# A change to a kernel

A Trainium2 kernel in Tile. Each change is traced through the code before it is run; then its result is given, and at the end why.

## The inputs

From the reference program:

~~~python
D_MODEL = 1024
BATCH = 1
SEQ = 256
DEPTH = 2
GRID_W = 64
CTX_LEN = 256
N_EVEN = (DEPTH + 1) // 2
N_ODD = DEPTH // 2
HEAD_DIM = 64
BLK = 128
A_HEADS = 4
A_DIM = 128
A_WIDTH = A_HEADS * A_DIM
A_CHUNK = 64
B_HEADS = 8
B_KV = 2
B_WIN = 128
C_HEADS = 8
C_KV = 2
D_HEADS = 8
NA_ROWS = 8
NA_COLS = 16
MIX_WIDTH = A_WIDTH + B_HEADS * HEAD_DIM
D_FF = 2816
ROPE_THETA = 10000.0
EPS = 1e-6
NEG = -1e30
EVEN_SPLITS = (A_WIDTH, A_WIDTH, A_WIDTH, A_WIDTH, 4 * A_HEADS, B_HEADS * HEAD_DIM, B_KV * HEAD_DIM, B_KV * HEAD_DIM)
ODD_SPLITS = (C_HEADS * HEAD_DIM, C_KV * HEAD_DIM, C_KV * HEAD_DIM, D_HEADS * HEAD_DIM, D_HEADS * HEAD_DIM, D_HEADS * HEAD_DIM)
EVEN_COLS = sum(EVEN_SPLITS)
ODD_COLS = sum(ODD_SPLITS)
f32 = jnp.float32
PLE_DIM = 256
BLOCK = 128
N_MIXERS = 3
LN_EPS = 1e-5
DEEPNORM_ALPHA = (2 * DEPTH) ** 0.25
DEEPNORM_BETA = (8 * DEPTH) ** -0.25
A_GROUPS = ((128, 1), (512, 4), (2048, 16))
A_HEADS_2 = D_MODEL // HEAD_DIM
B_KV_HEADS = 2
C_N_SEL = 16
def setup_inputs(seed=0):
    out = dict(first_inputs(seed))
    for name, value in second_inputs(seed + 1).items():
        if name != "x":
            out[name + "_2"] = value
    return out
def setup_inputs(seed=0):
    import zlib
    import numpy as np
    out = dict(_drawn_inputs(seed))
    spreads = {}
    factors = {'ada_b': 2.951,
     'norm_g': 8.0,
     'ffn_conv_b': 8.0,
     'mlstm_head_g': 8.0,
     'swa_qk_g': 8.0,
     'swa_sink': 8.0,
     'gqa_qk_g': 8.0,
     'na_qk_g': 8.0,
     'na_rpb': 8.0,
     'b_sinks_2': 8.0}
    for name, (base, spread) in spreads.items():
        noise = np.random.default_rng([zlib.crc32(name.encode()), seed]).standard_normal(out[name].shape)
        drawn = base * np.exp(spread * noise) if base else spread * noise
        out[name] = jnp.asarray(drawn.astype(out[name].dtype))
    for name, factor in factors.items():
        out[name] = (out[name] * factor).astype(out[name].dtype)
    return out
~~~

## The kernel

This version passes the check below. Parts that the changes do not touch are left out, as marked.

~~~python
from contextlib import ExitStack
import numpy as np
import concourse.bacc as _bacc
import concourse.bass as bass
import concourse.tile as _tile
from concourse import mybir
from concourse._compat import with_exitstack
F32 = mybir.dt.float32
F32R = mybir.dt.float32r
BF16 = mybir.dt.bfloat16
AF = mybir.ActivationFunctionType
ALU = mybir.AluOpType
# ... lines 13 to 22 left out
FPARTS = ((0, 4), (4, 4), (8, 4), (12, 4), (16, 4), (20, 2))
C_ADAB = 0
C_NG = C_ADAB + 96
C_CW = C_NG + 32
C_CB = C_CW + 264
# ... lines 28 to 46 left out
T_PS = 2688
T_NC = 2816
T_NS = 2944
T_NAM = 3072
T_RF = 3136
T_RB = 3648
T_MF = 4160
T_MB = 4672
T_SW1 = 5184
T_SW2 = 5312
# ... lines 57 to 62 stand in the diff
    i = np.arange(128)
    t[:, T_ID:T_ID + 128] = np.eye(128)
    t[:, T_J:T_J + 128] = np.eye(128)[::-1]
    t[:, T_TRIF:T_TRIF + 512] = np.tile(np.where(i[:, None] <= i[None, :], 0, NEG), (1, 4))
    t[:, T_TRIB:T_TRIB + 512] = np.tile(np.where(i[:, None] >= i[None, :], 0, NEG), (1, 4))
    tok = np.arange(256)
    f32 = np.float32
    freq = f32(10000.0) ** (-np.arange(0, 32, 2, dtype=f32) / f32(32))
    ar = (tok // 64).astype(f32)[:, None] * freq[None]
    ac = (tok % 64).astype(f32)[:, None] * freq[None]
    ang = np.concatenate([ar, ar, ac, ac], -1)
# ... lines 74 to 84 left out
    for b in range(2):
        s = slice(128 * b, 128 * b + 128)
        m = np.concatenate([g0[s], g1[s][:, s], g2[s][:, s]], -1)
# ... lines 88 to 90 left out
    cn = np.concatenate([np.cos(an), np.cos(an)], -1)
    sn = np.concatenate([-np.sin(an), np.sin(an)], -1)
# ... lines 93 to 113 left out
def _plan():
    p = []
    def cols(name, c0, cn=256, k0=0, kn=8, kind="g", at=0):
        p.append((kind, name, k0, kn, c0, cn, at))
    def ada(l, j, c):
        cols(("ada_w", l), 1024 * j + 256 * c, kind=("a", l, j, c))
    def adas(l, js):
        return [(l, j, c) for j in js for c in range(4)]
# ... lines 122 to 134 left out
    def ffn(l):
        for i, fp in enumerate(FPARTS):
            up(l, *fp)
            if i:
                down(l, *FPARTS[i - 1])
        down(l, *FPARTS[-1])
    def spread(extra, start, tail=0, skip=0):
        q = list(extra)
        body = p[start:]
        del p[start:]
        for i, x in enumerate(body):
            p.append(x)
            if i >= skip and len(q) > tail:
                ada(*q.pop(0))
        while q:
            ada(*q.pop(0))
# ... lines 151 to 158 left out
    n = len(p)
    for c0 in (2576, 2064, 2320, 0, 256, 1024, 1280):
        cols(e, c0, at=0 if c0 < 1024 else W_N)
    spread(adas(0, (2, 4)), n)
    n = len(p)
    cols(e, 1536)
    cols(e, 1792)
    wout(0, 1)
    wout(0, 0)
# ... lines 168 to 186 stand in the diff
            for s in range(3):
                cols(a, 3072 * g + 1024 * s + 256 * hg, at=W_N)
        cols(a, 9216 + 256 * hg, at=W_T)
    for half in range(2):
        for n in range(2):
            cols(("a_w_out_2", 0), 512 * n, 512, 4 * half, 4, at=W_T)
    cols(("ple_w_proj_2", 0), 0, 1024, 0, 2, at=W_T)
    for n in range(4):
        cols(("ple_w_gate_2", 0), 256 * n, at=W_T)
    b = ("b_w_in_2", 0)
    cols(b, 1024, at=W_N)
# ... lines 198 to 205 left out
        cols(("ple_w_gate_2", 1), 256 * n, at=W_T)
    return p
def _subs(kn, cn):
    if kn == 8:
        return [(4 * i, 4, 0, cn) for i in range(2)]
    return [(0, kn, cn // 2 * i, cn // 2) for i in range(2)]
class _Pipe:
    def __init__(self):
        self.pending, self.live = [], []
# ... lines 215 to 220 stand in the diff
        for d in self.later:
            d[0] -= cost
        while self.later and self.later[0][0] <= 0:
            self.later.pop(0)[1]()
    def flush(self):
        while self.later:
            self.later.pop(0)[1]()
    def add(self, stages, early=False):
        if not self.pending and not self.live:
            self.credit = 0.0
        self.pending.append((early, stages))
    def slot(self):
        for u in list(self.live):
            u.pop(0)()
            if not u:
                self.live.remove(u)
        if self.pending:
            early, u = self.pending.pop(0)
            if not early:
                self.flush()
# ... lines 241 to 246 stand in the diff
        if self.credit >= self.pace:
            self.credit = min(self.credit - self.pace, self.pace)
            self.slot()
    def settle(self, pending, total):
        while len(self.pending) > pending or len(self.pending) + len(self.live) > total:
            self.slot()
    def drain(self):
        self.settle(0, 0)
class _Rows:
    def __init__(self, pool):
        self.pool = pool
    def tile(self, shape, dt=F32, **kw):
        es = 2 if dt is BF16 else 4
        n = int(np.prod(shape[1:]))
        t = self.pool.tile([128, -(-n * es // 512) * 512 // es], dt, **kw)
        v = t[0:shape[0], 0:n]
        if len(shape) == 3:
            v = v.rearrange("p (a b) -> p a b", a=shape[1])
        elif len(shape) == 4:
            v = v.rearrange("p (a b c) -> p a b c", a=shape[1], b=shape[2])
        elif len(shape) == 5:
            v = v.rearrange("p (a b c d) -> p a b c d", a=shape[1], b=shape[2], c=shape[3])
        return v
class _K:
    def __init__(self, ctx, tc, aps, out, stop=None, dbg=None):
        self.ctx, self.tc, self.nc = ctx, tc, tc.nc
        self.aps, self.out = aps, out
# ... lines 274 to 276 left out
        pool = lambda n, b, **kw: ctx.enter_context(tc.tile_pool(name=n, bufs=b, **kw))
# ... lines 278 to 281 left out
        self.raw_p = rows("raw", 2)
        self.wp = rows("whl", 4)
        self.wx = None
        self.pool_lo = 0
# ... lines 286 to 288 left out
        self.pipe = _Pipe()
# ... lines 290 to 300 left out
    def nm(self, s):
        self.n += 1
        return f"{s}_{self.n}"
    def psum(self, tag, shape, bufs=None):
        kw = {} if bufs is None else {"bufs": bufs}
        n = int(np.prod(shape[1:]))
        t = self.ps.tile([128, 512], F32, tag=tag, name=self.nm(tag), **kw)
# ... lines 308 to 324 left out
    def e(self, *shape):
        n = int(np.prod(shape))
        v = self.tm.tile([128, 512], F32, tag="e", name=self.nm("e"))[:, 0:n]
        if len(shape) == 2:
            v = v.rearrange("p (a b) -> p a b", a=shape[0])
        elif len(shape) == 3:
            v = v.rearrange("p (a b c) -> p a b c", a=shape[0], b=shape[1])
        elif len(shape) == 4:
            v = v.rearrange("p (a b c d) -> p a b c d", a=shape[0], b=shape[1], c=shape[2])
        return v
    def ptile(self, tag):
        return self.ap.tile([128, 512], F32, tag=tag, name=self.nm(tag))
    def small(self, shape, tag):
        return self.sm.tile(list(shape), F32, tag=tag, name=self.nm(tag))
    def wraw(self):
        t = self.raw_p.tile([128, 2048], F32, tag="raw", name=self.nm("raw"))
        self.nc.sync.dma_start(t, self.aps["w"][self.wi])
        self.wi += 1
        return t
    def split(self, raw, kn, cn, at=0):
# ... lines 345 to 347 left out
        hi = p.tile([128, 1152], F32R, tag="hi", name=self.nm("whi"))[:, at:at + 1024]
        lo = p.tile([128, 1152], F32R, tag="lo", name=self.nm("wlo"))[:, at:at + 1024]
        nc.scalar.copy(hi, raw)
        if self.pool_lo and self.ws % self.pool_lo == 0:
            nc.gpsimd.tensor_tensor(lo, raw, hi.bitcast(F32), op=ALU.subtract)
        else:
            nc.vector.tensor_sub(lo, raw, hi.bitcast(F32))
        return tuple(t.rearrange("p (k c) -> p k c", k=kn) for t in (hi, lo))
    def prefetch(self, n):
        while len(self.ready) < n and self.wi < len(self.plan):
            kind, name, k0, kn, c0, cn, at = self.plan[self.wi]
            raw = self.wraw()
            if kind != "g":
                self.ready.append((kind, raw.rearrange("p (k c) -> p k c", k=kn)))
                continue
            W = []
            for x, (a, ka, b, cb) in enumerate(_subs(kn, cn)):
                W.append(self.split(raw[:, 1024 * x:1024 * x + 1024], ka, cb, at) + (a, ka, b, cb))
            self.ready.append((kind, W))
    def w(self):
        while True:
            self.prefetch(1)
            kind, W = self.ready.pop(0)
# ... lines 371 to 374 left out
    def flush_ada(self):
        while True:
            self.prefetch(1)
            if not self.ready or self.ready[0][0] == "g":
                self.pipe.flush()
                return
            kind, W = self.ready.pop(0)
# ... lines 382 to 391 left out
    def gemm_t(self, W, X, n, evac, k0=0, parts=None, hooks=()):
        sl = lambda m: slice(128 * m, 128 * m + 128)
        parts = parts or [(0, n)]
        if W[0][2] != W[1][2]:
            ms = W[0][5] // 128
            accs = [self.pg(128, n) for _ in range(ms)]
            for i, (a, b) in enumerate(parts):
                Xp = [t[:, :, a:b] for t in X]
                for x in range(2):
                    for m in range(ms):
                        self.mm_t(accs[m][:, a:b], W[x], sl(m), Xp, k0, x == 0, x == 1)
                        self.pipe.advance(3 * W[x][3] * (b - a))
                        if x and i == len(parts) - 1:
                            evac(m, accs[m])
                        self.pipe.tick(3 * W[x][3] * (b - a))
        else:
            hooks = list(hooks)
            for i, (a, b) in enumerate(parts):
                Xp = [t[:, :, a:b] for t in X]
                for x in range(2):
                    for m in range(W[x][5] // 128):
                        acc = self.pg(128, n)
                        self.mm_t(acc[:, a:b], W[x], sl(m), Xp, k0, True, True)
                        self.pipe.advance(3 * W[x][3] * (b - a))
# ... lines 416 to 419 left out
                        if hooks and i == len(parts) - 1:
                            hooks.pop(0)()
                        self.pipe.tick(3 * W[x][3] * (b - a))
            for h in hooks:
                h()
    def gemm_n(self, W, X, tb, out):
        nc = self.nc
        s = slice(tb * 128, tb * 128 + 128)
# ... lines 428 to 434 left out
        self.pipe.advance(24 * out.shape[-1])
        self.pipe.tick(24 * out.shape[-1])
    def constants(self):
        nc, cst = self.nc, self.cst
        a = self.aps
# ... lines 440 to 443 left out
        self.cols = cst.tile([128, C_N], F32, name="cols")
# ... lines 445 to 449 left out
        nc.scalar.activation(th, ct, AF.Tanh, scale=0.5)
        nc.vector.tensor_scalar(th, th, 0.5, 0.5, op0=ALU.mult, op1=ALU.add)
# ... lines 452 to 459 left out
        self.side = dict(l0=(0, 0, 1, 0), l1=(0, 0, 1, 0), a=(0, 0, 1, 0), b=(0, 0, 0, 0))
        self.to_act, self.rope_pool, self.lo_pool, self.norm_pool = self.side["l0"]
        self.H = [cst.tile([128, KD, 512], F32R, name=f"H{i}") for i in range(2)]
        self.rows = cst.tile([128, R_N], F32, name="rows")
        self.mod = [cst.tile([128, 6, 2, 8], F32, name=f"mod{l}") for l in range(2)]
# ... lines 465 to 472 left out
    def ada(self, kind, raw, now=False):
        nc = self.nc
        _, l, j, c = kind
        acc = self.po(128, 256) if now else self.pg(128, 256)
        for k in range(KD):
            g = 32 * (k % 4)
            nc.tensor.matmul(acc[g:g + 32], self.sc[:, k, :], raw[:, k], start=(k < 4), stop=(k >= 4))
        self.pipe.tick(2048)
# ... lines 481 to 485 left out
        def fin():
# ... lines 487 to 490 left out
            nc.vector.tensor_reduce(red, tp.rearrange("p q (g m) -> p q m g", g=4)[:, :, 0:2, :], axis=AX.X, op=ALU.add)
            o = self.mod[l][:, j, :, 2 * c:2 * c + 2].rearrange("p t q -> p q t")
            a0 = C_ADAB + 48 * l + 8 * j + 2 * c
            nc.vector.tensor_tensor(o, red, self.cols[:, a0:a0 + 2].unsqueeze(2).to_broadcast([128, 2, 2]), op=ALU.add)
            if j in (1, 4):
                g = C_NG + 16 * l + 8 * (j // 3) + 2 * c
                nc.vector.scalar_tensor_tensor(o, o, 1.0, self.cols[:, g:g + 2].unsqueeze(2).to_broadcast([128, 2, 2]),
                                               op0=ALU.add, op1=ALU.mult)
        if now:
# ... lines 500 to 505 stand in the diff
        acc, n, k = st
        sq = acc if k == 0 else self.e(n)
        if square:
            self.nc.scalar.activation(sq, src, AF.Square)
        elif k == 0:
            self.nc.vector.tensor_copy(sq, src)
        else:
            sq = src
        if k:
# ... lines 515 to 554 left out
    def modulate(self, l, w, segs, H, bc, h0=0, ks=range(KD)):
# ... lines 556 to 558 left out
        for k in ks:
# ... lines 560 to 562 left out
            for a, b, t in segs:
                sl = slice(a - t0, b - t0)
                A = self.mod[l][:, 3 * w + 1, t, k:k + 1]
                B = self.mod[l][:, 3 * w, t, k:k + 1]
                nc.scalar.activation(H[0][:, k, h0 + a - t0:h0 + b - t0], xr[:, sl], AF.Identity, bias=B, scale=A)
                nc.gpsimd.tensor_scalar(fu[:, sl], xr[:, sl], A, B, op0=ALU.mult, op1=ALU.add)
            nc.vector.tensor_sub(H[1][:, k, h0:h0 + n], fu, H[0][:, k, h0:h0 + n].bitcast(F32))
    def hilo(self, hi, lo, src, scale=None, pool=False):
        nc = self.nc
        if scale is None:
# ... lines 573 to 577 left out
        else:
            nc.scalar.activation(hi, src, AF.Copy if isinstance(scale, float) else AF.Identity, scale=scale)
            nc.vector.scalar_tensor_tensor(lo, src, scale, hi.bitcast(F32), op0=ALU.mult, op1=ALU.subtract)
    def dump(self, name, src, parts=None):
        if name in self.dbg:
            for sl, src in parts or [(slice(None), src)]:
                self.nc.sync.dma_start(self.dbg[name][:, sl], src)
def _mlstm_gates(K, hp, pool, dp, g):
    nc = K.nc
    gb = K.cols[:, C_GB:C_GB + 1]
    ws = [K.ptile("P") for _ in range(3)] + [K.ptile("PT") for _ in range(3)]
# ... lines 589 to 591 left out
    rst = [K.e(512) for _ in range(2)]
# ... lines 593 to 595 left out
    nc.vector.scalar_tensor_tensor(e1, f, -1.0, f, op0=ALU.mult, op1=ALU.max)
    nc.scalar.activation(e1, e1, AF.Exp, scale=-1.0)
    nc.scalar.activation(e1, e1, AF.Ln, bias=1.0)
    nc.vector.scalar_tensor_tensor(lf, f, 0.0, e1, op0=ALU.min, op1=ALU.subtract)
    for x, (of, ob) in enumerate(((T_RF, T_RB), (T_MF, T_MB))):
        nc.sync.dma_start(rst[x][0:32], K.tab_d[0:32, of:of + 512])
        nc.sync.dma_start(rst[x][32:36], K.tab_d[32:36, ob:ob + 512])
    a, b = slice(0, 32), slice(32, 36)
    nc.vector.tensor_tensor_scan(F[a], rst[0][a], lf[a], 0.0, ALU.mult, ALU.add)
    nc.vector.tensor_tensor_scan(F[b, ::-1], rst[0][b, ::-1], lf[b, ::-1], 0.0, ALU.mult, ALU.add)
# ... lines 606 to 621 left out
    nc.scalar.activation(fl, fl, AF.Exp, scale=-1.0)
# ... lines 623 to 634 left out
    cols = pool.tile([128, 14, 36], F32, name="mcols")
# ... lines 636 to 643 left out
    K.pipe.defer(40000, turn)
# ... lines 645 to 647 left out
class _Head:
    def __init__(self, K, pool, h, st, qT, kT, vN, tri):
        self.K, self.pool, self.h, self.st = K, pool, h, st
        self.qT, self.kT, self.vN, self.tri = qT, kT, vN, tri
        self.W, self.offs = [], []
    def rows(self):
        K = self.K
        self.m = []
        for d in range(2):
            r = self.h + 32 * d
            m = self.pool.tile([128, 512], F32, tag="mrow", name=K.nm("mrow"), bufs=4)
            K.nc.scalar.dma_start(m, self.st["Md"][r:r + 1, :].to_broadcast([128, 512]))
            self.m.append(m)
    def weights(self):
        K, nc, st = self.K, self.K.nc, self.st
        v = lambda t: t.rearrange("p (b s) -> p b s", b=4)
        for d in range(2):
# ... lines 665 to 668 left out
            pos = {blk: p for p, blk in enumerate(st["order"][d])}
            Wt = self.pool.tile([128, 1280], F32, tag="wt", name=K.nm("wt"), bufs=4)
            off = {}
            n = 0
            for i in range(4):
                for j in range(4):
# ... lines 675 to 678 left out
                    src, sg = (md, 1.0) if i == j else (m, -1.0)
                    nc.scalar.activation(Wt[:, n:n + 128], src[:, 128 * j:128 * j + 128], AF.Exp,
                                         bias=st["cols"][:, c, r:r + 1], scale=sg)
                    n += 128
            self.W.append(Wt)
            self.offs.append(off)
    def scores(self, i):
        K, nc, h = self.K, self.K.nc, self.h
# ... lines 687 to 689 left out
        for d in range(2):
            runs = []
            for j in range(4):
# ... lines 693 to 696 left out
                else:
                    runs.append([j, j + 1])
# ... lines 699 to 702 left out
    def out(self, j):
        K, nc, h, st = self.K, self.K.nc, self.h, self.st
        if j == 0:
            self.hn = self.pool.tile([128, 4, 128], F32, tag="hn", name=K.nm("hn"), bufs=2)
# ... lines 707 to 709 left out
        for d in range(2):
            iis = [i for i in range(4) if (i, j) in self.offs[d]]
            for x, i in enumerate(iis):
# ... lines 713 to 716 left out
        nc.vector.scalar_tensor_tensor(dn, o[:, :, 128], -1.0, st["cols"][:, 10 + j, h:h + 33:32], op0=ALU.mult,
# ... lines 718 to 721 left out
        nc.scalar.activation(hn[:, j], o[:, 0, 0:128], AF.Identity, scale=rc[:, 0:1])
        nc.vector.scalar_tensor_tensor(hn[:, j], o[:, 1, 0:128], rc[:, 1:2], hn[:, j], op0=ALU.mult, op1=ALU.add)
        junk = self.pool.tile([128, 128], F32, tag="junk", name=K.nm("junk"), bufs=2)
        nc.scalar.activation(junk, hn[:, j], AF.Square, accum_out=self.ssq[:, j:j + 1])
    def norm(self):
        K, nc = self.K, self.K.nc
        ms = K.small([128, 4], "hms")
        nc.vector.tensor_scalar(ms, self.ssq, 1.0 / 128.0, EPS, op0=ALU.mult, op1=ALU.add)
# ... lines 730 to 732 left out
    def turn(self, ta):
        K, nc, h = self.K, self.K.nc, self.h
# ... lines 735 to 737 left out
        nc.vector.scalar_tensor_tensor(self.qT[:, h], ta[:, h], 1.0, hT, op0=ALU.add, op1=ALU.mult)
def _heads(K, hd, gate, mixb, mul, segs):
    nc = K.nc
    def step(acc, W, s, X, k, first, last):
        hi, lo = W[0:2]
        nc.tensor.matmul(acc, hi[:, k % 4, s], X[0][:, k], start=first, stop=False)
        nc.tensor.matmul(acc, hi[:, k % 4, s], X[1][:, k], start=False, stop=False)
        nc.tensor.matmul(acc, lo[:, k % 4, s], X[0][:, k], start=False, stop=last)
        K.pipe.advance(1536)
    def filler():
        for c in range(2):
            W = K.w()
# ... lines 750 to 756 left out
        for c in range(2):
            W = K.w()
# ... lines 759 to 772 left out
        for _ in range(n):
# ... lines 774 to 810 left out
def _score(K, out, q, k, stop=True):
    K.nc.tensor.matmul(out, q[0], k[0], start=True, stop=False)
    K.nc.tensor.matmul(out, q[1], k[1], start=False, stop=stop)
def _rms8(K, ps, n, mul=None):
# ... lines 815 to 842 left out
def _attn_pair(K, nk, q, k, vv, ocol, post=None, scale=None, nscale=None, nsink=None, sink=None, masks=None, bias=None,
               idm=None, ident=None, early=False):
# ... lines 845 to 899 left out
def _unit(K, probs, kb, vv, ocol, ident, post, early=False):
# ... lines 901 to 918 left out
                u["T"].append(K.ptile("PT")[:, 0:128 * kb].rearrange("p (b q) -> p b q", b=kb))
# ... lines 920 to 923 left out
                    nc.vector.tensor_copy(u["T"][e], tp)
# ... lines 925 to 930 left out
                nc.tensor.matmul(o[64 * e:64 * e + 64], vv(e, b), u["T"][e][:, b], start=(b == 0), stop=(b == kb - 1))
# ... lines 932 to 936 left out
        self.K, self.shape, self.t = K, shape, None
# ... lines 938 to 941 left out
def _begin(K, H, segs, kT):
    nc, tc = K.nc, K.tc
    main = K.raw_p
    with tc.tile_pool(name="raw0", bufs=5, reuse_waits="tile") as rp:
        rp = _Rows(rp)
        def load():
            kind = K.plan[K.wi][0]
            K.raw_p = rp
            raw = K.wraw()
            K.raw_p = main
            return kind, raw.rearrange("p (k c) -> p k c", k=KD)
        A = [load(), load()]
        raw = [K.wraw()]
        gr = main.tile([128, 2048], F32, tag="raw", name="agw")[:, 0:1024]
        nc.sync.dma_start(gr, K.aps["agw"])
        A += [load() for _ in range(3)]
        bc = rp.tile([128, 512], F32, tag="bc0", name="bc0", bufs=1)
        K.rstd(segs, bc)
        W = {}
        def split(i, x):
            W[i, x] = K.split(raw[i][:, 1024 * x:1024 * x + 1024], 4, 256)
        split(0, 0), split(0, 1)
        gw = [rp.tile([128, 1024], F32R, tag=f"gw{i}", name=f"gw{i}", bufs=1) for i in range(2)]
        K.hilo(gw[0], gw[1], gr)
        gw = [t.rearrange("p (k c) -> p k c", k=KD) for t in gw]
        acc = [K.pg(128, 512) for _ in range(3)] + [K.pscore(128, 512)]
# ... lines 968 to 972 left out
        for c in range(5):
            if c < 4:
                for _ in range(2):
                    K.ada(*A.pop(0), True)
                if c == 0:
                    A.append(load())
                    raw.append(K.wraw())
                if c < 2:
                    A.append(load())
                K.modulate(0, 0, segs, H, bc, 0, (2 * c, 2 * c + 1))
                if c == 1:
                    split(1, 0)
# ... lines 985 to 987 left out
            for x in range(2):
                for m in range(2):
                    hi, lo = W[(c - 1) // 2, x]
                    s = slice(128 * m, 128 * m + 128)
                    for k in ks:
                        mm(acc[2 * x + m], hi[:, k % 4, s], lo[:, k % 4, s], k)
                if c == 2 and x == 0:
                    split(1, 1)
# ... lines 996 to 999 left out
        for m in range(4):
            nc.scalar.activation(kT[:, m], acc[m], AF.Copy, scale=128.0 ** -0.5)
    return ga
def _layer0(K):
    nc, tc = K.nc, K.tc
    cols, rows = K.cols, K.rows
    segs = ((0, 256, 1), (256, 512, 0))
    with tc.tile_pool(name="h0", bufs=1, reuse_waits="tile") as hp, ExitStack() as es:
        hp = _Rows(hp)
        H = K.H
        pool = _Rows(es.enter_context(tc.tile_pool(name="l0", bufs=1, reuse_waits="tile")))
        dp = es.enter_context(tc.tile_pool(name="md", bufs=1, space=bass.MemoryType.DRAM))
        kT = pool.tile([128, 4, 512], F32R, tag="kT", name="kT").bitcast(F32)
        ga = _begin(K, H, segs, kT)
        nc.sync.dma_start(rows, K.aps["rows"].partition_broadcast(128))
# ... lines 1015 to 1019 left out
        with tc.tile_pool(name="att0", bufs=4, reuse_waits="tile") as ap, tc.tile_pool(name="swa", bufs=1, reuse_waits="tile") as sp:
# ... lines 1021 to 1030 left out
            nc.vector.tensor_scalar(nsink, rows[:, R_SINK:R_SINK + 8], -1.0, None, op0=ALU.mult)
            def swa(q, pr, t, o):
                kvh = pr // 2
                h2 = slice(2 * pr, 2 * pr + 2)
# ... lines 1035 to 1038 left out
                _attn_pair(K, nk, [[q["T"][e][:, pr, 128 * t:128 * t + 128]] * 2 for e in range(2)],
# ... lines 1040 to 1048 left out
            K.pipe.pace = 7000
# ... lines 1050 to 1060 left out
            W = K.w()
            values(0, W, 0)
            values(0, W, 1)
            K.pipe.drain()
        with tc.tile_pool(name="mls", bufs=1, reuse_waits="tile") as mp:
# ... lines 1066 to 1073 left out
            nc.vector.tensor_scalar(hg2, cols[:, C_HG:C_HG + 4], 0.5, None, op0=ALU.mult)
# ... lines 1075 to 1079 left out
            W = K.w()
# ... lines 1081 to 1088 left out
            if K.stop == "mix0":
                for x in range(2):
                    K.dump("mix0" + "l" * x, None, [(slice(0, 4), mixa[x].bitcast(F32)),
                                                    (slice(4, 8), mixb[x].bitcast(F32))])
# ... lines 1093 to 1100 left out
def _ple_proj(K, pool, l):
# ... lines 1102 to 1104 left out
    nc.sync.dma_start(pr, K.aps["p"][l])
# ... lines 1106 to 1108 left out
    K.gemm_t(K.w(), (ph, pl), 256, lambda m, g: nc.scalar.activation(pp[:, m], g, AF.Copy, scale=0.5))
    return pp
def _wout(K, l, mix, segs, k0=0, parts=None, st=None, hooks=()):
    nc = K.nc
    t0 = segs[0][0]
    def evac(m, g, lo=0, hi=512):
        for a, b, t in segs:
# ... lines 1116 to 1118 left out
            nc.vector.scalar_tensor_tensor(x, g[:, a - t0:b - t0], K.mod[l][:, 2, t, m:m + 1], x, op0=ALU.mult,
# ... lines 1120 to 1125 left out
def _ffn(K, l, segs, st, nxt=None):
    nc, tc, cols = K.nc, K.tc, K.cols
    t0, n = segs[0][0], segs[-1][1] - segs[0][0]
    ns = n // 256
    with tc.tile_pool(name=f"f{l}", bufs=1, reuse_waits="tile") as pool, tc.tile_pool(name=f"fw{l}", bufs=3, reuse_waits="tile") as wx:
        pool, wx = _Rows(pool), _Rows(wx)
        H = [h[:, :, t0:t0 + n] for h in K.H]
        split = len(segs) > 1
# ... lines 1134 to 1137 left out
        cb = cols[:, C_CB + 44 * l:C_CB + 44 * l + 44]
        nc.vector.tensor_scalar(hw[:, 0:3], cw[:, :, 22:44], 0.5, None, op0=ALU.mult)
        nc.vector.tensor_scalar(hw[:, 3], cb[:, 22:44], 0.5, None, op0=ALU.mult)
        def conv(g, w0, w1, w2, b):
            y = K.e(n)
            nc.scalar.activation(y, g, AF.Identity, bias=b, scale=w1)
            yv = y.rearrange("p (s t) -> p s t", s=ns)
            gv = g.rearrange("p (s t) -> p s t", s=ns)
            nc.vector.scalar_tensor_tensor(yv[:, :, 1:], gv[:, :, :-1], w0, yv[:, :, 1:], op0=ALU.mult, op1=ALU.add)
            nc.vector.scalar_tensor_tensor(yv[:, :, :-1], gv[:, :, 1:], w2, yv[:, :, :-1], op0=ALU.mult, op1=ALU.add)
            return y
        parts = {}
        K.wx = wx
        def glu(f, Gh, Gl, fi, gate, val):
            th = K.e(n)
            nc.scalar.activation(th, gate, AF.Tanh, scale=0.5)
            nc.vector.scalar_tensor_tensor(gate, th, 1.0, gate, op0=ALU.add, op1=ALU.mult)
            nc.vector.tensor_mul(val, gate, val)
            K.hilo(Gh[:, fi], Gl[:, fi], val)
        def up(i):
            f0, fn = FPARTS[i]
            G = pool.tile([128, 2, 4, n], F32R, tag="G", name=K.nm("G"), bufs=2)
            parts[i] = (G[:, 0], G[:, 1])
            for s in range(fn // 2):
                gates = {}
                def eg(m, g):
                    f = f0 + 2 * s + m
                    gates[m] = conv(g, cw[:, 0, f:f + 1], cw[:, 1, f:f + 1], cw[:, 2, f:f + 1], cb[:, f:f + 1])
# ... lines 1166 to 1169 left out
                first = ((256, 512), (0, 256)) if split and i == 0 and s == 0 else None
                K.gemm_t(K.w(), H, n, eg, 0, first)
                K.gemm_t(K.w(), H, n, ev)
        def down(i, st=None):
            fn = FPARTS[i][1]
            def evac(m, g, lo=0, hi=512):
                for a, b, t in segs:
                    if a - t0 < lo or b - t0 > hi:
                        continue
                    x = K.xt[:, m, a:b]
                    nc.vector.scalar_tensor_tensor(x, g[:, a - t0:b - t0], K.mod[l][:, 5, t, m:m + 1], x,
                                                   op0=ALU.mult, op1=ALU.add)
                    if st:
                        K.stat_add(st[t], x)
            cuts = ((256, 512), (0, 256)) if split and fn < 4 else None
            for c in range(2 if fn == 4 else 1):
# ... lines 1186 to 1195 stand in the diff
        down(len(FPARTS) - 1, nst)
        K.lookahead = 1
        K.wx = None
        K.flush_ada()
    K.dump(f"x{l}", K.xt)
    return nst
def _kv_gqa(K, pool, W, H, g, cs, sn, order):
    nc = K.nc
    C, S = _gain_tables(K, pool, g, cs, sn, K.nm("kg"))
    v = pool.tile([128, 4, 128], F32, name=K.nm("v"))
    kt = pool.tile([128, 2048], F32R, tag="kT2", name=K.nm("kT2"))
    kT = [kt[:, 1024 * i:1024 * i + 1024].rearrange("p (h k) -> p h k", h=2) for i in range(2)]
    rk = pool.tile([128, 2, 4], F32, name=K.nm("rk"))
    for t in order:
# ... lines 1210 to 1233 left out
        def turn(t, out):
# ... lines 1235 to 1238 left out
            sl = slice(256 * t, 256 * t + 256)
            K.hilo(kT[0][:, :, sl], kT[1][:, :, sl], tp.rearrange("p h b q -> p h (b q)"))
        K.pipe.defer(14000, lambda t=t, out=out: turn(t, out))
    return dict(kT=kT, v=v)
def _q_gqa(K, pool, H, g, cs, sn, tbs, half=None):
    nc = K.nc
    C, S = _gain_tables(K, pool, g, cs, sn, K.nm("qg"))
    r = pool.tile([128, 4, 8], F32, name=K.nm("qr"))
    nr = pool.tile([128, 4, 8], F32, name=K.nm("qnr"))
    nt = 128 * (tbs[-1] + 2 - tbs[0])
    T = [pool.tile([128, 4, nt], F32R, name=K.nm("qT2")) for _ in range(2)]
    q = dict(T=T, r=r, nr=nr)
    for c in range(2):
        W = K.w()
        for t0 in tbs:
# ... lines 1254 to 1259 left out
            hs = slice(4 * c, 4 * c + 4)
# ... lines 1261 to 1263 left out
            nc.gpsimd.tensor_scalar(nr[:, t0:t0 + 2, hs], rv, -1.0, 0.0, op0=ALU.mult, op1=ALU.add)
# ... lines 1265 to 1277 left out
            K.pipe.defer(14000, lambda d=[x[:, 2 * c:2 * c + 2, o:o + 256] for x in T], q=qe: _tpose_stack(
# ... lines 1279 to 1281 left out
def _layer1(K, st):
# ... lines 1283 to 1285 left out
    K.pool_lo = K.plo["l1"]
    K.to_act, K.rope_pool, K.lo_pool, K.norm_pool = K.side["l1"]
    with tc.tile_pool(name="l1", bufs=1, reuse_waits="tile") as pool, \
            tc.tile_pool(name="att1", bufs=3, reuse_waits="tile") as ap:
        pool, ap = _Rows(pool), _Rows(ap)
        K.ap = ap
# ... lines 1292 to 1298 left out
        rp = K.aps["rpb"]
        def load_bias(t):
            nb = pool.tile([128, 2048], F32R, tag="nab" if t == 0 else "kT2", name=K.nm("nab")).bitcast(F32)
# ... lines 1302 to 1313 left out
        def gqa(q, pr, t, o):
            kvh = pr // 2
            h2 = slice(2 * pr, 2 * pr + 2)
            _attn_pair(K, 512, [[q["T"][e][:, pr, 128 * t:128 * t + 128]] * 2 for e in range(2)],
# ... lines 1318 to 1321 left out
        def gqa_out(pr, o):
            K.hilo(mix[0][:, pr], mix[1][:, pr], o)
            if pr == 3:
                nb.append(load_bias(1))
# ... lines 1326 to 1330 left out
        K.pipe.pace = 12000
# ... lines 1332 to 1336 left out
        def na(pr, t):
            o = _Out(K, 128, 1, 128)
            sl = slice(128 - 128 * t, 256 - 128 * t)
# ... lines 1340 to 1344 left out
        for kind, c in ((0, 0), (2, 0), (1, 0), (0, 1), (2, 1), (1, 1)):
            W = K.w()
            for t in ((0, 1) if kind < 2 else (1,)):
# ... lines 1348 to 1359 left out
                if kind == 0:
# ... lines 1361 to 1364 left out
                    K.pipe.defer(14000, lambda d=[y[:, 2 * c:2 * c + 2, 256 * t:256 * t + 256] for y in kT], x=x:
# ... lines 1366 to 1368 left out
                def wr(o, hs):
                    for z in range(2):
                        nc.vector.tensor_tensor(o[:, :, :, z], p4[:, :, hs],
                                                r4[:, :, hs].unsqueeze(3).to_broadcast([128, 2, 2, 64]),
                                                op=ALU.mult)
                _stack_k(K, [y[:, 4 * c:4 * c + 4] for y in qT], wr, J)
            if kind == 1:
# ... lines 1376 to 1378 left out
                K.pipe.pace = 9000
        K.pipe.settle(8, 8)
        K.pipe.pace = 4000
        _wout(K, 1, mix, lat)
        K.pipe.drain()
# ... lines 1384 to 1389 left out
    K.pool_lo = K.plo["f1"]
    _ffn(K, 1, lat, st)
def _stack_k(K, dst, write, perm=None):
# ... lines 1393 to 1400 left out
    for y in range(2):
        x = K.e(2, 2, 2, 64)
        write(x, slice(2 * y, 2 * y + 2))
        K.pipe.defer(14000, lambda y=y, x=x: turn(y, x))
def _wout_ln(K, mix, y, pool, n):
    nc = K.nc
    mean = K.cmean[:, 0:1].to_broadcast([128, 128])
    acc = [K.stat(256) for _ in range(2)]
    cb = pool.tile([128, 256], F32, name=f"lnc{n}")
# ... lines 1410 to 1412 left out
    def shift():
# ... lines 1414 to 1416 left out
        nc.scalar.activation(cb, bc, AF.Copy, scale=4.0)
        for k in (4, 5, 6, 7, 0, 1):
            nc.vector.tensor_sub(y[:, k], y[:, k], cb)
        add(0)
        add(1)
    def evac(m, g):
        nc.vector.tensor_add(y[:, m], y[:, m], g)
        if m == 1:
            K.pipe.defer(2000, shift)
        if m == 3:
            K.pipe.flush()
        if m in (2, 3):
            pre.append(m)
# ... lines 1430 to 1455 left out
    nc, cols = K.nc, K.cols
# ... lines 1457 to 1466 left out
        nc.scalar.activation(th, g, AF.Tanh, scale=0.5)
# ... lines 1468 to 1471 left out
def _rope2(K, ps, C, S, parts=False):
# ... lines 1473 to 1493 left out
        nc.vector.tensor_scalar(q, t, scale, None, op0=ALU.mult)
# ... lines 1495 to 1509 left out
def _silu2(K, W, H, dst):
    nc = K.nc
    def evac(m, g):
        th = K.e(256)
        nc.scalar.activation(th, g, AF.Tanh, scale=0.5)
        nc.vector.scalar_tensor_tensor(dst[:, m], th, 1.0, g, op0=ALU.add, op1=ALU.mult)
# ... lines 1516 to 1519 left out
    K.hilo(hi, lo, y, pool=K.lo_pool)
def _wout2(K, mix, x, half):
    nc = K.nc
    def evac(m, g):
        if half == 0:
            nc.vector.scalar_tensor_tensor(x[:, m], x[:, m], ALPHA, g, op0=ALU.mult, op1=ALU.add)
# ... lines 1526 to 1529 left out
def _block2a(K):
    nc, tc = K.nc, K.tc
    K.pool_lo = K.plo["a"]
    K.to_act, K.rope_pool, K.lo_pool, K.norm_pool = K.side["a"]
    with tc.tile_pool(name="a2", bufs=1, reuse_waits="tile") as pool, tc.tile_pool(name="aw", bufs=2, reuse_waits="tile") as wx, ExitStack() as es:
        pool, wx = _Rows(pool), _Rows(wx)
        K.wx = wx
        qp = _Rows(es.enter_context(tc.tile_pool(name="a2q", bufs=2, reuse_waits="tile")))
        K.ap = _Rows(es.enter_context(tc.tile_pool(name="att2", bufs=3, reuse_waits="tile")))
        xp = pool.tile([128, KD, 256], F32, name="xp")
        H = [h[:, :, 0:256] for h in K.H]
        for k in range(KD):
            src = K.xt[:, k, 256:512].rearrange("p (c b a) -> p a b c", a=4, b=4)
            nc.gpsimd.tensor_scalar(xp[:, k].rearrange("p (a b c) -> p a b c", a=4, b=4), src, 1.0, 0.0,
                                    op0=ALU.mult, op1=ALU.add)
            K.hilo(H[0][:, k], H[1][:, k], xp[:, k])
        (cq, ck), (sq, sk) = _tables2(K, qp, T_PC, T_PS, -0.125, "pt")
        mk = K.table(T_MA, 1024, qp, "mka", bufs=1).rearrange("p (b n) -> p b n", b=2)
        zs = pool.tile([128, KD, 256], F32, name="zsa")
        mx = [h[:, :, 256:512] for h in K.H]
        def gemms(hg):
            qT = [qp.tile([128, 2, 256], F32, tag=f"qTa{i}", name=K.nm("qTa"), bufs=1) for i in range(2)]
            kT = [qp.tile([128, 2, 256], F32, tag=f"kTa{i}", name=K.nm("kTa"), bufs=1) for i in range(2)]
            qS = [qp.tile([128, 2, 256], F32R, tag=f"qS{i}", name=K.nm("qS")) for i in range(2)]
            kS = [qp.tile([128, 4, 256], F32R, tag=f"kS{i}", name=K.nm("kS")) for i in range(2)]
            v = [qp.tile([128, 2, 256], F32, tag=f"va{i}", name=K.nm("va"), bufs=1 if i else 2) for i in range(3)]
            for g in range(3):
                for s in range(3):
                    if g == 1:
                        K.pipe.settle(0, 0 if s == 2 else 4)
                    W = K.w()
# ... lines 1561 to 1563 left out
                    if s == 2:
                        nc.scalar.activation(v[g], ps, AF.Copy, scale=0.5)
                    else:
                        q, q2 = _rope2(K, ps, cq if s == 0 else ck, sq if s == 0 else sk, g == 0 and s == 1)
                        if g:
                            K.pipe.defer(14000, lambda d=(qT if s == 0 else kT)[g - 1], q=q: _tpose4(K, d, q))
# ... lines 1570 to 1574 left out
                        else:
                            K.pipe.defer(14000, lambda q=q: _tpose_stack(K, qS, q))
            _silu2(K, K.w(), H, zs[:, 2 * hg:2 * hg + 2])
            return qT, kT, qS, kS, v
        def unit(hg, pr, t, o, qT, kT, qS, kS, v):
            ts = slice(128 * t, 128 * t + 128)
            def probs():
                P = [K.ptile("P") for _ in range(2)]
# ... lines 1583 to 1585 left out
                for e in range(2):
                    S = K.pscore(128, 512)
                    r = slice(64 * e, 64 * e + 64)
# ... lines 1589 to 1594 left out
                    nc.scalar.activation(P[e], Sm, AF.Exp, bias=nb[:, e:e + 1], scale=-1.0,
# ... lines 1596 to 1610 left out
        K.pipe.pace = 10000
# ... lines 1612 to 1614 left out
        K.pipe.drain()
        es.close()
        K.wx = None
        pool2 = _Rows(es.enter_context(tc.tile_pool(name="a2b", bufs=1, reuse_waits="tile")))
# ... lines 1619 to 1624 left out
def _block2b(K):
    nc, tc, rows = K.nc, K.tc, K.rows
    K.pool_lo = K.plo["b"]
    K.to_act, K.rope_pool, K.lo_pool, K.norm_pool = K.side["b"]
    with tc.tile_pool(name="b2", bufs=1, reuse_waits="tile") as pool, tc.tile_pool(name="b2q", bufs=2, reuse_waits="tile") as qp, \
            tc.tile_pool(name="att3", bufs=4, reuse_waits="tile") as ap, tc.tile_pool(name="bw", bufs=2, reuse_waits="tile") as wx:
        pool, qp, ap, wx = _Rows(pool), _Rows(qp), _Rows(ap), _Rows(wx)
        K.ap = ap
        K.wx = wx
# ... lines 1634 to 1643 left out
        nc.vector.tensor_scalar(nsink, rows[:, R_BSINK:R_BSINK + 16], -1.0, None, op0=ALU.mult)
        zs = pool.tile([128, KD, 256], F32, name="zsb")
        mx = [h[:, :, 0:256] for h in K.H]
        W = K.w()
# ... lines 1648 to 1651 left out
        nc.scalar.activation(v, ps[:, :, 128:256], AF.Copy, scale=0.5)
# ... lines 1653 to 1669 left out
        def gemms(hg):
            K.pipe.settle(4, 4)
            ps = K.pg(128, 2, 256)
            W = K.w()
            for b in range(2):
                K.gemm_n(W, H, b, ps[:, b])
            q, _ = _rope2(K, ps, cq, sq)
            qT = [qp.tile([128, 2, 256], F32R, tag=f"qTb{i}", name=K.nm("qTb")) for i in range(2)]
            K.pipe.defer(14000, lambda: _tpose_stack(K, qT, q))
            _silu2(K, K.w(), H, zs[:, 2 * hg:2 * hg + 2])
            return qT
        def unit(hg, pr, t, o, qT):
            kt = 2 * hg + pr
            kvh = kt // 4
            h2 = slice(2 * kt, 2 * kt + 2)
# ... lines 1685 to 1692 left out
        K.pipe.pace = 5000
        K.lag = 1
# ... lines 1695 to 1701 left out
        K.pipe.drain()
# ... lines 1703 to 1709 left out
def kernel_body(ctx: ExitStack, tc: _tile.TileContext, aps, out, stop=None, dbg=None):
    K = _K(ctx, tc, aps, out, stop, dbg)
# ... lines 1712 to 1718 left out
def _colmaj(v):
    return np.ascontiguousarray(np.asarray(v).reshape(-1, 128).T)
def _layout(i):
    i = {k: np.asarray(v) for k, v in i.items()}
    out = {}
    kt = lambda a: np.ascontiguousarray(a.reshape(-1, 128, a.shape[-1]).transpose(1, 0, 2))
    x = np.concatenate([i["ctx"][0], i["x"][0]], 0)
    out["xt"] = kt(np.ascontiguousarray(x.T))
    out["ct"] = kt(np.stack([i["c"][0], i["c_ctx"]], -1))
    gb = i["mlstm_gate_b"][0].reshape(4, 4)
# ... lines 1729 to 1735 left out
    out["cols"] = np.ascontiguousarray(np.concatenate(
        [_colmaj(i[n]) for n in ("ada_b", "norm_g", "ffn_conv_w", "ffn_conv_b", "mlstm_head_g", "ln_g_2", "ln_b_2")]
        + [g], 1))
    out["rows"] = np.concatenate([i[n].reshape(-1) for n in ("swa_qk_g", "gqa_qk_g", "na_qk_g", "swa_sink",
                                                             "b_sinks_2")])
    out["rpb"] = np.ascontiguousarray(i["na_rpb"].reshape(-1))
    p = i["p_2"][:, 0]
    p = np.stack([p[0][PERM], p[1]])
    out["p"] = np.stack([kt(np.ascontiguousarray(p[l].T)) for l in range(2)])
    plan = _plan()
    w = np.empty((len(plan), 128, 2048), np.float32)
    for n, (kind, (name, l), k0, kn, c0, cn, _) in enumerate(plan):
        for x, (a, ka, b, cb) in enumerate(_subs(kn, cn)):
            src = i[name][l][128 * (k0 + a):128 * (k0 + a + ka), c0 + b:c0 + b + cb]
# ... lines 1750 to 1755 stand in the diff
    arrays = {f"in_{k}_dram": v for k, v in _layout(inputs).items()}
    nc = _bacc.Bacc("TRN2", target_bir_lowering=False, num_devices=1, dynamic_dma_scratch_size=1024)
    aps = {
        k[3:-5]: nc.dram_tensor(k, v.shape, mybir.dt.from_np(v.dtype), kind="ExternalInput").ap()
        for k, v in arrays.items()
    }
    out = nc.dram_tensor("out_0_dram", (128, KD, 256), F32, kind="ExternalOutput").ap()
    with _tile.TileContext(nc) as tc:
        kernel_body(tc, aps, out)
    r = _run(nc, [arrays], core_ids=[0])
    got = np.asarray(r.results[0]["out_0_dram"])
    return np.ascontiguousarray(got.transpose(1, 0, 2).reshape(D, 256).T)[None]
~~~

## The check

Each version is built for the chip and then run in the instruction-level simulator with its race detector on. The run must end, and the outputs must be finite and agree with the reference within bounds. A version can fail by a data race, a semaphore race, a deadlock, NaN or inf, wrong values, a read of memory that it has not written, or a refusal by the build. The simulator fills memory that was never written with NaN and refuses most reads of bytes that still belong to an earlier tile. Tile gives a tile its slot at its first write; tiles of one tag take their slots in the order in which the code first writes them, while other ready work may be reordered; a deadlock over slots is found when the kernel is built.

## Change 1, to the kernel above

~~~diff
--- before.py
+++ after.py
@@ -57,6 +57,8 @@
 T_MB0 = 5440
 T_MB1 = 5568
 T_N = 5824
+VECTOR = [(1, j, c) for j in (1, 0, 2, 4, 3, 5) for c in range(4)]
+VPACE = 8600
 PERM = [16 * c + 4 * b + a for a in range(4) for b in range(4) for c in range(16)]
 def _tables():
     t = np.zeros((128, T_N), np.float32)
@@ -168,19 +170,15 @@
     a3, a5 = adas(0, (3,)), adas(0, (5,))
     spread(a3 + a5[:2], n, 1)
     n = len(p)
-    late = adas(1, (2, 4, 3, 5))
     ffn(0)
-    spread(a5[2:] + adas(1, (1, 0)) + late[:9], n, 1)
+    spread(a5[2:], n, 1)
     o = ("odd_w_in", 0)
     n = len(p)
     for c0 in (512, 0, 256, 1280, 768, 1792, 1536, 1024, 2048):
         cols(o, c0, at=W_N)
     wout(1, 0)
     wout(1, 1)
-    spread(late[9:16 - 1], n, 1, 3)
-    n = len(p)
     ffn(1)
-    spread(late[16 - 1:], n)
     a = ("a_w_in_2", 0)
     for hg in range(4):
         for g in range(3):
@@ -215,6 +213,7 @@
         self.pace = 1e9
         self.credit = 0.0
         self.later = []
+        self.side = None
     def defer(self, cost, fn):
         self.later.append([cost, fn])
     def advance(self, cost):
@@ -241,6 +240,8 @@
             u.pop(0)()
             self.live.append(u)
     def tick(self, cost):
+        if self.side:
+            self.side(cost)
         if not self.pending and not self.live:
             return
         self.credit += cost
@@ -500,6 +501,46 @@
             fin()
         else:
             self.pipe.defer(6000, fin)
+    def vector_ada(self, pool):
+        nc = self.nc
+        cb = pool.tile([128, 2, 1024], F32, name="cb")
+        nc.sync.dma_start(cb.rearrange("p t k -> p (t k)"), self.aps["cb"].partition_broadcast(128))
+        jobs = [(l, j, 2 * c + q, n, q) for n, (l, j, c) in enumerate(VECTOR) for q in range(2)]
+        def fetch(i):
+            t = pool.tile([128, 1024], F32, tag="ar", name=self.nm("ar"), bufs=3)
+            nc.sync.dma_start(t, self.aps["v"][jobs[i][3]][:, 1024 * jobs[i][4]:1024 * jobs[i][4] + 1024])
+            return t
+        tiles = [fetch(0), fetch(1)]
+        yield
+        for t in range(2):
+            for s in (slice(0, 512), slice(512, 1024)):
+                sg = self.e(512)
+                nc.scalar.activation(sg, cb[:, t, s], AF.Tanh, scale=0.5)
+                nc.vector.tensor_scalar(sg, sg, 0.5, 0.5, op0=ALU.mult, op1=ALU.add)
+                nc.vector.tensor_mul(cb[:, t, s], cb[:, t, s], sg)
+            yield
+        for i, (l, j, m, _, _) in enumerate(jobs):
+            raw = tiles.pop(0)
+            if i + 2 < len(jobs):
+                tiles.append(fetch(i + 2))
+            a0 = C_ADAB + 48 * l + 8 * j + m
+            out = self.mod[l][:, j, :, m:m + 1]
+            for t in range(2):
+                prod = raw if t else pool.tile([128, 1024], F32, tag="prod", name=self.nm("prod"), bufs=1)
+                nc.vector.tensor_tensor_reduce(prod, raw, cb[:, t], 1.0, self.cols[:, a0:a0 + 1], ALU.mult, ALU.add,
+                                               out[:, t])
+                if t and j in (1, 4):
+                    g = C_NG + 16 * l + 8 * (j // 3) + m
+                    nc.vector.tensor_scalar(out, out, 1.0, self.cols[:, g:g + 1], op0=ALU.add, op1=ALU.mult)
+                yield
+    def side_step(self, steps):
+        state = [0.0]
+        def step(cost):
+            state[0] += cost
+            if state[0] >= VPACE:
+                state[0] -= VPACE
+                next(steps, None)
+        return step
     def stat(self, n):
         return [self.sa.tile([128, n], F32, tag=f"st{n}", name=self.nm("st")), n, 0]
     def stat_add(self, st, src, square=True):
@@ -1186,10 +1227,20 @@
                 K.gemm_t(K.w(), parts[i], n, lambda m, g, *r: evac(4 * c + m, g, *r), 0, cuts,
                          K.norm(st[0], l + 1, 0, segs[1], 256, 3) if st else ())
         K.wide = True
+        steps = None
+        if split:
+            steps = K.vector_ada(pool)
+            next(steps)
+            K.pipe.side = K.side_step(steps)
         for i in range(len(FPARTS)):
+            if split:
+                K.pool_lo = int(0 < i < len(FPARTS) - 1)
             up(i)
             if i:
                 down(i - 1)
+        K.pipe.side = None
+        for _ in steps or ():
+            pass
         K.lookahead = 0
         K.wide = False
         nst = nxt(segs) if nxt else None
@@ -1750,6 +1801,9 @@
             w[n, :, 1024 * x:1024 * x + 1024] = src.reshape(ka, 128, cb).transpose(1, 0, 2).reshape(128, 1024)
     out["w"] = w
     out["tab"] = _tables()
+    out["cb"] = np.concatenate([i["c"][0], i["c_ctx"]])
+    out["v"] = np.stack([i["ada_w"][l][:, 1024 * j + 256 * c:1024 * j + 256 * c + 256].T.reshape(2, 128, 1024)
+                         .transpose(1, 0, 2).reshape(128, 2048) for l, j, c in VECTOR])
     return out
 def kernel(**inputs):
     from concourse.bass_utils import run_bass_kernel_spmd as _run
~~~

### Trace

1. Hunks in order.
 - `VECTOR` lists 24 triples for layer 1, and `VPACE` is 8600.
 - The plan drops every layer 1 `ada` entry. `spread(a5[2:] + adas(1, (1, 0)) + late[:9], n, 1)` becomes `spread(a5[2:], n, 1)`, and the two later spreads go.
 - `_Pipe` gains `side`, called at the head of `tick`.
 - `vector_ada` adds the tiles `cb`, `ar` (3 slots), `prod` (1 slot) and `e`, and writes `mod[1]`.
 - `_ffn` starts and drains the generator and sets `pool_lo`.
 - `_layout` adds the DRAM arrays `cb` and `v`.

2. `VECTOR` and `v`. The slice `ada_w[l][:, 1024j+256c : +256]` is [1024, 256]. After `.T.reshape(2, 128, 1024).transpose(1, 0, 2)` row p holds, at 1024q+k, the weight from input k to output 128q+p. Job 0 is n=0, j=1, c=0, q=0, so m=0. Job 1 has m=1. Job 47 is n=23, j=5, c=3, q=1, so m=7. The fetch `1024 * jobs[i][4]` picks the matching q half. The bias column 48l+8j+m agrees with the old `8 * j + 2 * c` taken over two columns. Layout and indices agree.

3. The token order. `out["cb"]` concatenates `c[0]` and `c_ctx`, so t=0 is `c` and t=1 is the context, as in the `np.stack` that builds `ct`. The in-place gate forms x·(0.5·tanh(x/2)+0.5), which is x·sigmoid(x). For j in (1, 4), the factor (out+1)·g is applied once, after both t, to [128, 2, 1]. The old `fin` computed the same.

4. The operands. `tensor_tensor_reduce(prod, raw, cb[:, t], 1.0, self.cols[...], ...)` has two SBUF inputs starting at partition 0, so the quadrant hang of the Trainium skill's page "VectorE: DVE Perf Modes" does not arise. Its output for t=1 is `raw` itself at equal addresses, element over element, and that page denies a two-tensor operation the 2-port mode that reorders halves. The builder's argument order cannot be confirmed from printed lines; the Trainium skill does not say.

5. Slots of `ar`. Can three slots jam? Tiles 0 and 1 are fetched first. Job 0 pops tile 0 and fetches 2 into the third slot. Job 1 fetches 3 into the slot of tile 0, whose two reductions are earlier in the code. A middle trip, job 20, fetches 22 into the slot of 19, already consumed. Jobs 46 and 47 fetch nothing, since `i + 2 < len(jobs)` is false. Each wait points to earlier work, so no cycle forms. `prod` has one slot and only its own instruction uses it. `sg` is consumed two instructions after its first write.

6. Space. The new tiles take 8 + 12 + 4 = 24 KiB in the pool `f0`. With `G` at 32 KiB and `fw0` at 27 KiB the phase holds about 83.5 KiB, as far as the lines show. In `_block2a` the visible tiles already pass 90 KiB: 16 in `a2`, 44 in `a2q`, 18 in `aw` and 12 in `att2`. The resident total is not printed, but nothing points to an overflow.

7. The pacing hook. `tick` calls `side`, which calls `next(steps, None)`. The generator calls neither `tick` nor `K.w`, so it is not re-entered. Leftover steps are drained by `for _ in steps or ():` before `nxt(segs)` and the last `down`, the printed users of `mod[1]` there. `_Pipe.side` and `_K.side` sit on different objects.

8. `pool_lo`. For i = 0 and 5 it is 0; for i = 1 to 4 it is 1, so `self.ws % 1 == 0` sends every low-half subtraction to GpSimd. Its operands `raw`, `hi` and `lo` are all SBUF, so the ban on PSUM for that engine is not touched.

9. The plan, by hand. `a5 = adas(0, (5,))` is [(0,5,0), (0,5,1), (0,5,2), (0,5,3)]. The first two go into the previous spread. `a5[2:]` is therefore [(0,5,2), (0,5,3)]. In `spread`, `tail` is 1 and `skip` is 0, and the test is `if i >= skip and len(q) > tail`.
 - Body item 0: `len(q)` is 2 > 1, so (0,5,2) is placed.
 - Body item 1: `len(q)` is 1, and 1 > 1 is false.
 - Every later item, through the final `down(l, *FPARTS[-1])`: false again.
 - After the body, `while q:` places (0,5,3), behind all of the layer 0 FFN weights.
 Before the change the queue was 2 + 8 + 9 = 19 long, so (0,5,3) was placed after item 1 and the tail was a layer 1 entry. The shortened list makes the held-back entry one that this FFN itself needs.

10. Who reads that chunk? `ada` and its `fin` write `self.mod[l][:, j, :, 2 * c:2 * c + 2]`; for (0,5,3) these are `mod[0][:, 5, :, 6:8]`. `down`'s `evac` reads `K.mod[l][:, 5, t, m:m + 1]` with m = 4·c + m, so for fn = 4 and c = 1 it reaches m = 6 and 7. The first such read is in `down(0)`, called at i = 1.

11. Could something write it earlier? `vector_ada` covers only l = 1. `prefetch` with lookahead only appends raw tiles to `ready`; entries leave in plan order through `ready.pop(0)`. The entry stands behind the last weight of `down(5)`, so it is first reached by `K.flush_ada()` at the end of `_ffn`, after all six `down` calls. `deps` cannot help: the read precedes the write in the code, so the write is ordered after it. Lines 465 to 472 are left out, so an initial fill of `mod` cannot be excluded; with one the result would be wrong values.

12. Consequence. In `down(0)`, m = 6 and 7, `scalar_tensor_tensor(x, g, mod[0][:,5,t,m], x, ...)` takes a scalar from bytes of `mod0` that nothing has written. The simulator holds NaN there, which spreads into `xt` rows 6 and 7 and then everywhere.

13. Weighing. The new vector path, slots and layouts close on printed lines. The plan fault is certain on every schedule, because it lies in the code order itself. The forecast is a read of never-written bytes of `mod[0]` in the layer 0 FFN, which would also show as NaN; wrong values follow only if an unseen line fills `mod`.

Verdict before the run: it reads memory that it has not written, or goes out of bounds (chance of passing: 4 in 100).

### Result

The version read memory that it had not written, or went out of bounds.

~~~text
RuntimeError: Attempt to read data for sbuf tensor mod0_105 (id: 17) accessed memory that's uninitialized
~~~

## Trying a fix

Step 9 found this fault: `mod0` in the message is layer 0's `mod` tile; 105 and 17 merely identify the tensor. The entry held back is (0,5,3). The repair must place it before `down(0)`; dropping the tail argument of that `spread` call does this directly.

~~~diff
--- before.py
+++ after.py
@@ -172,5 +172,5 @@
     n = len(p)
     ffn(0)
-    spread(a5[2:], n, 1)
+    spread(a5[2:], n)
     o = ("odd_w_in", 0)
     n = len(p)
~~~

With `tail` at 0, (0,5,2) follows body item 0 and (0,5,3) item 1, the places that both had before the change. `down(0)` starts only after the eight weight entries of two `up` calls, so `mod[0]` is complete. Both gate steps should fall before the first `conv` tile, so `e` should not jam. Unseen remain the argument order of `tensor_tensor_reduce` and numerical bounds, which the first fault may have hidden. Chance of passing: 83 in 100.

The patched version passed the check.

The run confirms that the lost place of (0,5,3) was the fault; the patched version was not run on a chip. The patch cures it and gives up only the held-back tail; the vector path for layer 1 stays. Handing all of `a5` to the previous `spread` would be another place. That `e` did not jam shows in the pass, while the step timing in the forecast was estimated. The forecast's "must place it before `down(0)`" is stricter than needed: the chunk has to be written before its first read, of m = 6, inside that call. The count of eight weight entries is read from the `K.w()` calls in `_ffn`; the plan's own `up` and the lines of `w` that hand on an `ada` entry are left out.

## Why change 1 failed

The rule comes from the code: `spread` places an entry inside the body only while `len(q) > tail` and appends the rest, so whatever it holds back must not be needed by that body. Before the change the long queue protected these lines: its held-back entry belonged to layer 1. A chip would be harmed (not run): with the read before the write, leftover SBUF bytes would scale those FFN outputs.

The trace in hindsight. Step 9 decided it by running `spread` on two entries; steps 10 and 11 found the reader and the late writer. Step 6 is false in "already pass 90 KiB": its listed parts, 16 + 44 + 18 + 12, make exactly 90. Step 7 counts `nxt(segs)` among the printed users of `mod[1]`, but no printed line shows it reading that tile; the printed use is the `K.norm` call with `l + 1` in the last `down`. Step 11 names `deps`, which the printed code does not hold; its point stands, since the write comes after the read in the code. It is false in "only appends raw tiles": `prefetch` splits entries of kind "g" first, and only the `ada` entries stay raw. Step 12 is false in "which spreads into `xt` rows 6 and 7": the simulator refused the read, so nothing spread, and "would also show as NaN" in step 13 falls with it.

The result settles step 11's doubt over lines 465 to 472: no fill covered the bytes read. Step 4 left the argument order of `tensor_tensor_reduce` unconfirmed, and step 6 rested on an unprinted resident total; the patched version passed with that call and those tiles. No second fault showed.

To carry over. When a change shortens a list fed to a scheduler that holds back its last entries, rerun the placement by hand and check that each entry held back is still produced before its first reader.
